# A change to a kernel

A Trainium2 kernel in raw Bass. Each change is traced through the code before it is run; then its result is given, and at the end why.

## The inputs

From the reference program:

~~~python
D_MODEL = 1024
BATCH = 1
SEQ = 2048
DEPTH = 1
HEAD_DIM = 64
N_Q_HEADS = 16
N_KV_HEADS = 4
GROUP = N_Q_HEADS // N_KV_HEADS
ATTN_WIDTH = N_Q_HEADS * HEAD_DIM
KV_WIDTH = N_KV_HEADS * HEAD_DIM
WINDOW = 128
BLOCK = 128
ROT_DIM = HEAD_DIM // 4
ROPE_THETA = 500000.0
NEG_INF = -1e30
LRU_WIDTH = 1024
LRU_BLOCKS = 16
LRU_BLOCK_W = LRU_WIDTH // LRU_BLOCKS
CONV_W = 4
LRU_C = 8.0
MIX_WIDTH = ATTN_WIDTH + LRU_WIDTH
IN_DIM = ATTN_WIDTH + 2 * KV_WIDTH + ATTN_WIDTH + 2 * LRU_WIDTH
SPLITS = tuple(np.cumsum([ATTN_WIDTH, KV_WIDTH, KV_WIDTH, ATTN_WIDTH, LRU_WIDTH]).tolist())
EPS = 1e-6
kernel_name = "hymba_swa_sink_rglru_hybrid"
_drawn_inputs = setup_inputs
def setup_inputs(seed: int = 0) -> dict:
    key = jax.random.key(seed)
    ks = jax.random.split(key, 16)
    f32 = jnp.float32
    x = jax.random.normal(ks[0], (BATCH, SEQ, D_MODEL), f32)
    ln_gain = 1.0 + 0.02 * jax.random.normal(ks[1], (DEPTH, D_MODEL), f32)
    w_in = jax.random.normal(ks[2], (DEPTH, D_MODEL, IN_DIM), f32) * D_MODEL ** -0.5
    sinks = 0.5 * jax.random.normal(ks[3], (DEPTH, N_Q_HEADS), f32)
    conv_w = jax.random.normal(ks[4], (DEPTH, CONV_W, LRU_WIDTH), f32) * CONV_W ** -0.5
    conv_b = 0.02 * jax.random.normal(ks[5], (DEPTH, LRU_WIDTH), f32)
    w_rgate = jax.random.normal(ks[6], (DEPTH, LRU_BLOCKS, LRU_BLOCK_W, LRU_BLOCK_W), f32) * LRU_BLOCK_W ** -0.5
    b_rgate = 0.02 * jax.random.normal(ks[7], (DEPTH, LRU_WIDTH), f32)
    w_igate = jax.random.normal(ks[8], (DEPTH, LRU_BLOCKS, LRU_BLOCK_W, LRU_BLOCK_W), f32) * LRU_BLOCK_W ** -0.5
    b_igate = 0.02 * jax.random.normal(ks[9], (DEPTH, LRU_WIDTH), f32)
    a0 = jax.random.uniform(ks[10], (DEPTH, LRU_WIDTH), f32, 0.9, 0.999)
    sig = a0 ** (1.0 / LRU_C)
    lru_lambda = jnp.log(sig) - jnp.log1p(-sig)
    attn_out_gain = 1.0 + 0.02 * jax.random.normal(ks[11], (DEPTH, ATTN_WIDTH), f32)
    lru_out_gain = 1.0 + 0.02 * jax.random.normal(ks[12], (DEPTH, LRU_WIDTH), f32)
    w_out = jax.random.normal(ks[13], (DEPTH, MIX_WIDTH, D_MODEL), f32) * MIX_WIDTH ** -0.5
    final_gain = 1.0 + 0.02 * jax.random.normal(ks[14], (D_MODEL,), f32)
    return {"x": x, "ln_gain": ln_gain, "w_in": w_in, "sinks": sinks,
            "conv_w": conv_w, "conv_b": conv_b, "w_rgate": w_rgate, "b_rgate": b_rgate,
            "w_igate": w_igate, "b_igate": b_igate, "lru_lambda": lru_lambda,
            "attn_out_gain": attn_out_gain, "lru_out_gain": lru_out_gain,
            "w_out": w_out, "final_gain": final_gain}
def setup_inputs(seed=0):
    import zlib
    import numpy as np
    out = dict(_drawn_inputs(seed))
    spreads = {}
    factors = {'sinks': 8.0,
     'b_rgate': 8.0,
     'b_igate': 8.0,
     'attn_out_gain': 5.649,
     'lru_out_gain': 5.897,
     'final_gain': 2.871}
    for name, (base, spread) in spreads.items():
        noise = np.random.default_rng([zlib.crc32(name.encode()), seed]).standard_normal(out[name].shape)
        drawn = base * np.exp(spread * noise) if base else spread * noise
        out[name] = __import__('jax').numpy.asarray(drawn.astype(out[name].dtype))
    for name, factor in factors.items():
        out[name] = (out[name] * factor).astype(out[name].dtype)
    return out
~~~

## The kernel

This version passes the check below. Parts that the changes do not touch are left out, as marked.

~~~python
from contextlib import ExitStack
import numpy as np
import concourse.bass as bass
from concourse import mybir
F32 = mybir.dt.float32
F32R = mybir.dt.float32r
BF16 = mybir.dt.bfloat16
U8 = mybir.dt.uint8
ALU = mybir.AluOpType
ACT = mybir.ActivationFunctionType
AXX = mybir.AxisListType.X
P = 128
SEQ, D = 2048, 1024
KC = D // P
HD = 64
KV, GQ = 4, 4
BLK = 128
ROT = HD // 4
T = 512
NBLK = T // BLK
NQUART = SEQ // T
NITER = NQUART * KV
LRU_W = 1024
UNITS = LRU_W // P // KV
BW = 64
EPS = 1e-6
# ... lines 27 to 32 stand in the diff
COL_Q, COL_K, COL_V = 0, 1024, 1024 + KV * HD
COL_GA = COL_V + KV * HD
# ... lines 35 to 38 left out
WSLOTS = 3
# ... lines 40 to 49 left out
class Signal:
    def __init__(self, ctx, nc, name, per, unit=1, lead=1, ahead=0):
        self.sem = ctx.enter_context(nc.semaphore(name))
        self.name, self.per, self.unit, self.lead, self.count = name, per, unit, lead, 0
        self.prime = (lead * per - ahead) * unit
        self.ahead = ahead
    def at(self, n, k):
        return self.sem, n * (self.per * self.unit) + (self.lead * self.per + k) * self.unit
    def one(self):
        self.count += 1
        return self.sem, self.unit
    def checked(self, bodies, beyond=0):
        assert self.count == bodies * self.per + self.ahead + beyond, (self.name, self.count, self.per)
def hymba_kernel(nc, x, ln_gain, w_in, sinks, conv_w, conv_b, w_rgate, b_rgate, w_igate, b_igate,
# ... lines 64 to 77 stand in the diff
            return ctx.enter_context(nc.sbuf_tensor(name, shape, dt))
        def sem(name):
            return ctx.enter_context(nc.semaphore(name))
        def signal(name, per, unit=1, ahead=0):
            s = Signal(ctx, nc, name, per, unit, lead=2, ahead=ahead)
            signals.append(s)
# ... lines 84 to 96 stand in the diff
        cap = sb("cap", [P, 2, BLK])
        sink_all = sb("sink_all", [P, KV * GQ])
# ... lines 99 to 105 left out
        k_carry, o_low = kc_ol[0:HD], kc_ol[HD:]
# ... lines 107 to 110 left out
        v_carry = sb("v_carry", [P, KV, HD])
# ... lines 112 to 119 left out
        p_hi_c = sb("p_hi_c", [P, GQ, BLK], F32R)
        p_lo_c = sb("p_lo_c", [P, GQ, BLK], F32R)
# ... lines 122 to 135 stand in the diff
        gw_raw = sb("gw_raw", [P, UNITS, 2, P])
        gw_hi = sb("gw_hi", [P, UNITS, 2, P], F32R)
        gw_lo = sb("gw_lo", [P, UNITS, 2, P], F32R)
        ring = ctx.enter_context(nc.psum_tensor("ring", [P, RING, T], F32))
        ps_s = ctx.enter_context(nc.psum_tensor("ps_s", [P, GQ, 2 * BLK], F32))
        ps_t = ctx.enter_context(nc.psum_tensor("ps_t", [P, GQ, BLK], F32))
        ps_v = ctx.enter_context(nc.psum_tensor("ps_v", [P, GQ, BLK], F32))
        primed = sem("primed")
        consts_in = sem("consts_in")
        zeroed = sem("zeroed")
# ... lines 146 to 151 left out
        pro = [pro_x_in, pro_sq, pro_ms, pro_root, pro_rs, pro_norm, pro_T, pro_hi, pro_lo]
        table_in = sem("table_in")
        settled = sem("settled")
        w_in_dma = [signal(f"w_in_dma{s}", 4 if s == 0 else 3, 16, ahead=2 if s == 0 else 1)
                    for s in range(WSLOTS)]
# ... lines 157 to 162 left out
        x_in = signal("x_in", 1, 16)
        x_sq = signal("x_sq", 1)
        x_ms = signal("x_ms", 1)
        x_root = signal("x_root", 1)
        x_rs = signal("x_rs", 1)
        x_norm = signal("x_norm", 1)
# ... lines 169 to 196 left out
        p_low = signal("p_low", NBLK)
# ... lines 198 to 202 left out
        ya_done = signal("ya_done", NBLK)
        ya_out = signal("ya_out", 1, 16)
        sq_made = signal("sq_made", 4)
        sq_added = signal("sq_added", 4)
        xl_prev = signal("xl_prev", UNITS)
        xl_in = signal("xl_in", UNITS)
        u_conv = signal("u_conv", 3 * UNITS)
        xl_kept = signal("xl_kept", UNITS)
# ... lines 211 to 216 left out
        one_minus = signal("one_minus", UNITS)
# ... lines 218 to 220 left out
        scanned = signal("scanned", UNITS)
        h_kept = signal("h_kept", UNITS)
# ... lines 223 to 229 stand in the diff
        def bank_free(n, r):
            before = (r - RING) % NR
            late = 0 if r >= RING else 1
# ... lines 233 to 239 stand in the diff
                        quarter_start(qp, par)
                    eng.sem_inc(settled, 1)
                    with eng.Fori(0, KV - 1) as g:
# ... lines 243 to 252 stand in the diff
            chan = lambda v: v.rearrange("o (u p) -> p (o u)", p=P)
            sp.dma_start(ident[:, :], identity).then_inc(consts_in, 16)
            sp.dma_start(gain_row[:, :], ln_gain.broadcast_to([P, D])).then_inc(consts_in, 16)
            sp.dma_start(sink_all[:, :], sinks.broadcast_to([P, KV * GQ])).then_inc(consts_in, 16)
            with nc.allow_non_contiguous_dma(reason="per-channel parameters, a few KB once"):
                for i in range(CONV):
                    sp.dma_start(prm[:, :, C_W0 + i], conv_w[0, i:i + 1, :].rearrange(
# ... lines 260 to 268 stand in the diff
                             w_in[0, :, bass.ds(col, P)].rearrange("(k p) c -> p k c", p=P)
                             ).then_inc(*w_in_dma[i % WSLOTS].one())
            def load_next(n, g):
                sp.wait_ge(*w_low.at(n, KVG + 1 - WSLOTS))
# ... lines 273 to 308 left out
                load_next(n, following)
# ... lines 310 to 338 stand in the diff
                pool.wait_ge(*i_x.at(n, u + 1))
                nc.gpsimd.tensor_tensor(ri[u][:, :], ri[u][:, :], hs[u][:, :], ALU.mult
# ... lines 341 to 354 left out
            def sine_q(n, j):
                pool.wait_ge(*q_turn.at(n, 2 * j + 2))
                nc.gpsimd.tensor_tensor(swp[:, :], swp[:, :], sinT[:, :], ALU.mult
                                        ).then_inc(*q_sin.one())
# ... lines 359 to 398 stand in the diff
                m, i = (n, i) if i < NG else (n + 1, i - NG)
                s = i % WSLOTS
                act.wait_ge(*w_in_dma[s].at(m, W_DMA_AT[i]))
# ... lines 402 to 411 left out
            def square_x(n, xin, xsq, free):
                act.wait_ge(*xin)
                act.wait_ge(*free)
                nc.scalar.activation(a2[:, :].bitcast(BF16), xb[:, :], ACT.Square, accum_out=xs[:, 0:1]
                                     ).then_inc(*xsq.one())
# ... lines 417 to 477 left out
            def body(n, g, par, qp, following, nxt_par):
# ... lines 479 to 507 left out
                def lru_in(u):
# ... lines 509 to 517 stand in the diff
                                         ).then_inc(*ring_act.one())
                def high_u(u):
                    act.wait_ge(*u_conv.at(n, 3 * u + 3))
                    act.wait_ge(*ring_ready.at(n, R_I0 + 1 if u else R_I1 + 1 - NR))
# ... lines 522 to 529 stand in the diff
                    act.wait_ge(*ring_ready.at(n, (R_R0, R_R1)[u] + 1))
                    act.wait_ge(*scanned.at(n, u + 1 - UNITS))
                    act.sem_inc(settled, 1)
                    nc.scalar.activation(ra[u][:, :], bank((R_R0, R_R1)[u]), ACT.Tanh, scale=0.5,
                                         bias=prm[:, G, C_BR:C_BR + 1]).then_inc(*ring_act.one())
# ... lines 535 to 547 left out
                    act.sem_inc(settled, 1)
                    nc.scalar.activation(ri[u][:, :], bank((R_I0, R_I1)[u]), ACT.Tanh, scale=0.5,
                                         bias=prm[:, G, C_BI:C_BI + 1]).then_inc(*ring_act.one())
# ... lines 551 to 558 stand in the diff
                act.wait_ge(*ring_ready.at(n, R_I1 + 1 - NR))
                nc.scalar.activation(gw_hi[:, :, :, :], gw_raw[:, :, :, :], ACT.Copy).then_inc(*gw_high.one())
# ... lines 561 to 572 stand in the diff
                root_x(n, x_ms.at(n, 1), x_root)
# ... lines 574 to 622 left out
        def _(dve):
# ... lines 624 to 637 left out
# ... lines 638 to 644 stand in the diff
# ... lines 645 to 659 left out
            def stat_x(sq_in, xms):
                dve.wait_ge(*sq_in)
                nc.vector.tensor_scalar(xs[:, 1:2], xs[:, 0:1], 1.0 / D, EPS, ALU.mult, ALU.add
                                        ).then_inc(*xms.one())
# ... lines 664 to 763 left out
            def body(n, g, par, qp, following, nxt_par):
# ... lines 765 to 807 left out
                def gather_o(b):
# ... lines 809 to 817 left out
                    y = ya[:, :, b * BLK:(b + 1) * BLK]
# ... lines 819 to 827 stand in the diff
                    for i in range(3):
# ... lines 829 to 838 stand in the diff
                    nc.vector.tensor_tensor(u_lo[:, :], cu[u][:, :], f(u_hi[:, :]), ALU.subtract
# ... lines 840 to 846 stand in the diff
                    stt(out=hs[u][:, :], in0=a2[:, :], scalar=1.0, in1=hs[u][:, :], op0=ALU.add,
                        op1=ALU.mult).then_inc(*one_minus.one())
# ... lines 849 to 851 left out
                def lru_scan(u):
                    G = g * UNITS + u
                    dve.wait_ge(*scan_in.at(n, u + 1))
                    dve.wait_ge(*h_kept.at(n, u))
                    dve.wait_ge(*one_minus.at(n, u + 1))
                    nc.vector.tensor_tensor_scan(hs[u][:, :], ra[u][:, :], ri[u][:, :], h_carry[:, G, :],
                                                 ALU.mult, ALU.add).then_inc(*scanned.one())
# ... lines 859 to 865 stand in the diff
                nc.vector.tensor_tensor(gw_lo[:, :, :, :], gw_raw[:, :, :, :], f(gw_hi[:, :, :, :]),
                                        ALU.subtract).then_inc(*gw_low.one())
# ... lines 868 to 878 stand in the diff
# ... lines 879 to 922 left out
        def _(pe):
# ... lines 924 to 954 left out
            def body(n, g, par, qp, following, nxt_par):
                def score(b):
# ... lines 957 to 960 left out
                    for h in range(GQ):
                        for k, st, sp_ in ((k_hi, True, False), (k_lo, False, True)):
# ... lines 963 to 970 stand in the diff
                    last.then_inc(*p_T.one())
# ... lines 972 to 992 left out
                def turn_x():
                    pe.wait_ge(*x_norm.at(n, 1))
                    for half in range(2):
                        pe.wait_ge(*bank_free(n, R_XT0 + half))
                        for k in range(4):
                            c = half * 4 + k
                            last = nc.tensor.transpose(bank(R_XT0 + half)[:, k * P:(k + 1) * P],
                                                       xb[:, c * P:(c + 1) * P], ident[:, :])
                        last.then_inc(*ring_ready.one())
                project(n, XL0, par)
# ... lines 1003 to 1008 stand in the diff
# ... lines 1009 to 1028 left out
            iterations(pe, body)
# ... lines 1030 to 1038 stand in the diff
        def sem(name):
# ... lines 1040 to 1074 stand in the diff
        x_in = [signal(f"x_in_b{s}", 1, 16) for s in range(2)]
        product = signal("product", 2)
        added = signal("added", 4)
        sq_done = signal("sq_done", 2)
        mean = signal("mean", 2)
# ... lines 1080 to 1231 stand in the diff
    inv = np.float32(500000.0) ** (-np.arange(0, ROT, 2, dtype=np.float32) / np.float32(ROT))
# ... lines 1233 to 1264 left out
~~~

## The check

Each version is built for the chip and then run in the instruction-level simulator with its race detector on. The run must end, and the outputs must be finite and agree with the reference within bounds. A version can fail by a data race, a semaphore race, a deadlock, NaN or inf, wrong values, a read of memory that it has not written, or a refusal by the build. The simulator fills memory that was never written with NaN and refuses most reads of bytes that still belong to an earlier tile.

## Change 1, to the kernel above

~~~diff
--- before.py
+++ after.py
@@ -27,6 +27,7 @@
 MIX = 2048
 EC = MIX // P
 NTOK = SEQ // P
+LAG = 4
 CONV = 4
 BIG = 3.0e38
 NEG = -1.0e30
@@ -64,14 +65,25 @@
                  lru_lambda, attn_out_gain, lru_out_gain, w_out, final_gain,
                  rope_cos, rope_sin, first_cap, identity, out):
     y_dram = nc.dram_tensor("y_scratch", (EC, P, SEQ), F32, kind="Internal").ap()
-    sq_dram = nc.dram_tensor("sq_scratch", (P, 2, SEQ), F32, kind="Internal").ap()
     with ExitStack() as top:
-        ident = top.enter_context(nc.sbuf_tensor("ident", [P, P], F32))
+        def sb(name, shape, dt=F32):
+            return top.enter_context(nc.sbuf_tensor(name, shape, dt))
+        ident = sb("ident", [P, P])
+        ones = sb("ones", [P, 1])
+        w_raw = sb("w_raw", [P, WSLOTS, KC * P])
+        egain = sb("egain", [P, EC])
+        acc = sb("acc", [P, 2, 2, T])
+        sums = sb("sums", [P, 2, NTOK + NBLK])
+        shared = (ident, ones, w_raw, egain, acc, sums)
         phase_a(nc, x, ln_gain, w_in, sinks, conv_w, conv_b, w_rgate, b_rgate, w_igate, b_igate,
-                lru_lambda, rope_cos, rope_sin, first_cap, identity, y_dram, sq_dram, ident)
-        phase_b(nc, x, attn_out_gain, lru_out_gain, w_out, final_gain, y_dram, sq_dram, out)
+                lru_lambda, attn_out_gain, lru_out_gain, w_out, rope_cos, rope_sin, first_cap, identity,
+                y_dram, shared)
+        phase_b(nc, x, w_out, final_gain, y_dram, out, shared)
 def phase_a(nc, x, ln_gain, w_in, sinks, conv_w, conv_b, w_rgate, b_rgate, w_igate, b_igate,
-            lru_lambda, rope_cos, rope_sin, first_cap, identity, y_dram, sq_dram, ident):
+            lru_lambda, attn_out_gain, lru_out_gain, w_out, rope_cos, rope_sin, first_cap, identity,
+            y_dram, shared):
+    ident, ones, w_raw_flat, egain, acc, sums = shared
+    w_raw = w_raw_flat[:, :, :].rearrange("p s (k c) -> p s k c", k=KC)
     with ExitStack() as ctx:
         signals = []
         def sb(name, shape, dt=F32):
@@ -84,13 +96,11 @@
             return s
         h_hi = sb("h_hi", [P, 2, KC, T], F32R)
         h_lo = sb("h_lo", [P, 2, KC, T], F32R)
-        w_raw = sb("w_raw", [P, WSLOTS, KC, P])
         w_hi = sb("w_hi", [P, WSLOTS, KC, P], F32R)
         w_lo = sb("w_lo", [P, WSLOTS, KC, P], F32R)
         xb = sb("xb", [P, D])
         gain_row = sb("gain_row", [P, D])
         xs = sb("x_stat", [P, 4])
-        acc = sb("acc", [P, 2, T])
         cosT = sb("cosT", [P, T])
         sinT = sb("sinT", [P, T])
         prev_mask = sb("prev_mask", [P, GQ, BLK], U8)
@@ -122,14 +132,14 @@
         o_sb = sb("o_sb", [P, 2, BLK])
         ya = sb("ya", [P, 2, T])
         sq = sb("sq", [P, T])
-        xl = [sb(f"xl{u}", [P, CONV - 1 + T]) for u in range(UNITS)]
+        xl = sb("xl", [P, CONV - 1 + T])
         cu = [sb(f"cu{u}", [P, T]) for u in range(UNITS)]
         u_hi = sb("u_hi", [P, T], F32R)
         u_lo = sb("u_lo", [P, T], F32R)
         ra = [sb(f"ra{u}", [P, T]) for u in range(UNITS)]
         a2 = sb("a2", [P, T])
         ri = [sb(f"ri{u}", [P, T]) for u in range(UNITS)]
-        gl = [sb(f"gl{u}", [P, T]) for u in range(UNITS)]
+        gl = sb("gl", [P, T])
         hs = [sb(f"hs{u}", [P, T]) for u in range(UNITS)]
         x_carry = sb("x_carry", [P, LRU_W // P, CONV - 1])
         h_carry = sb("h_carry", [P, LRU_W // P, 1])
@@ -223,7 +233,9 @@
         gl_tanh = signal("gl_tanh", UNITS)
         yl_done = signal("yl_done", UNITS)
         yl_out = [signal(f"yl_out{u}", 1, 16) for u in range(UNITS)]
-        acc_out = sem("acc_out")
+        stat_sum = Signal(ctx, nc, "stat_sum", 1)
+        stat_kept = Signal(ctx, nc, "stat_kept", 1)
+        quarterly = [stat_sum, stat_kept]
         acc_zero = sem("acc_zero")
         bank = lambda r: ring[:, r % RING, :]
         f = lambda ap: ap.bitcast(F32)
@@ -233,7 +245,7 @@
             if before in FREED_BY_ACT:
                 return ring_act.at(n, FREED_BY_ACT.index(before) + 1 - late * len(FREED_BY_ACT))
             return ring_dve.at(n, FREED_BY_DVE.index(before) + 1 - late * len(FREED_BY_DVE))
-        def iterations(eng, body, quarter_start=None, quarter_end=None):
+        def iterations(eng, body, quarter_start=None):
             with eng.Fori(0, NQUART // 2) as qp:
                 for par in range(2):
                     if quarter_start:
@@ -243,10 +255,7 @@
                         body(qp * (2 * KV) + (g + par * KV), g, par, qp, g + 1, par)
                     eng.sem_inc(settled, 1)
                     body(qp * (2 * KV) + (KV - 1 + par * KV), KV - 1, par, qp, 0, 1 - par)
-                    if quarter_end:
-                        quarter_end(qp, par)
-                        eng.sem_inc(settled, 1)
-        N_CONST = 12
+        N_CONST = 14
         block = ctx.enter_context(nc.Block())
         @block.sync
         def _(sp):
@@ -260,9 +269,12 @@
                         "o (u p) -> p (o u)", p=P)).then_inc(consts_in, 16)
                 for col, v in ((C_CB, conv_b), (C_BR, b_rgate), (C_BI, b_igate), (C_LAM, lru_lambda)):
                     sp.dma_start(prm[:, :, col], chan(v)).then_inc(consts_in, 16)
+                for i, v in enumerate((attn_out_gain, lru_out_gain)):
+                    sp.dma_start(egain[:, i * (EC // 2):(i + 1) * (EC // 2)],
+                                 v.rearrange("o (e p) -> p (o e)", p=P)).then_inc(consts_in, 16)
             sp.dma_start(cap[:, :, :], first_cap).then_inc(consts_in, 16)
             sp.wait_ge(primed, 1)
-            sp.wait_ge(zeroed, 7)
+            sp.wait_ge(zeroed, 9)
             def load_group(n, i, col):
                 sp.wait_ge(*w_low.at(n, i + 1 - WSLOTS))
                 sp.dma_start(w_raw[:, i % WSLOTS, :, :],
@@ -310,29 +322,28 @@
             iterations(sp, body)
             for s in range(WSLOTS):
                 sp.wait_ge(*w_low.at(NITER, s + 1 - WSLOTS))
-                sp.sem_inc(w_in_dma[s].sem, w_in_dma[s].per * 16)
+                sp.dma_start(w_raw_flat[:, s, :], w_out[0, s * P:(s + 1) * P, :]).then_inc(w_in_dma[s].sem, 16)
         @block.gpsimd
         def _(pool):
-            for s in signals + pro:
+            for s in signals + quarterly + pro:
                 pool.sem_inc(s.sem, s.prime)
             pool.sem_inc(primed, 1)
-            for ap in (k_carry, v_carry[:, :, :], x_carry[:, :, :], h_carry[:, :, :], gw_raw[:, :, :, :]):
+            for ap in (k_carry, v_carry[:, :, :], x_carry[:, :, :], h_carry[:, :, :], gw_raw[:, :, :, :],
+                       acc[:, :, :, :]):
                 nc.gpsimd.memset(ap, 0.0).then_inc(zeroed, 1)
-            nc.gpsimd.memset(acc[:, :, :], 0.0).then_inc(acc_zero, 1)
-            pool.wait_ge(acc_zero, 1)
-            pool.dma_start(sq_dram[:, :, 0:T], acc[:, :, :]).then_inc(acc_out, 16)
+            nc.gpsimd.memset(ones[:, :], 1.0).then_inc(zeroed, 1)
             def quarter_start(qp, par):
                 q = qp * 2 + par
-                pool.wait_ge(acc_out, q * 16 + 16)
+                pool.wait_ge(*stat_sum.at(q, 0))
                 pool.sem_inc(settled, 1)
-                nc.gpsimd.memset(acc[:, :, :], 0.0).then_inc(acc_zero, 1)
-                pool.wait_ge(acc_zero, q + 2)
-            def add_square(n, i, y, which, ready):
+                nc.gpsimd.memset(acc[:, par, :, :], 0.0).then_inc(acc_zero, 1)
+                pool.wait_ge(acc_zero, q + 1)
+            def add_square(n, par, i, y, which, ready):
                 pool.wait_ge(*ready)
                 pool.wait_ge(*sq_added.at(n, i))
                 nc.gpsimd.tensor_tensor(sq[:, :], y, y, ALU.mult).then_inc(*sq_made.one())
                 pool.wait_ge(*sq_made.at(n, i + 1))
-                nc.gpsimd.tensor_tensor(acc[:, which, :], acc[:, which, :], sq[:, :], ALU.add
+                nc.gpsimd.tensor_tensor(acc[:, par, which, :], acc[:, par, which, :], sq[:, :], ALU.add
                                         ).then_inc(*sq_added.one())
             def lru_tail(n, u):
                 pool.wait_ge(*root.at(n, u + 1))
@@ -359,40 +370,33 @@
             def body(n, g, par, qp, following, nxt_par):
                 lru_tail(n, 0)
                 lru_tail(n, 1)
-                lru_gate(n, 0)
+                lru_gate(n, par, 0)
                 p_current(n, 0)
                 p_current(n, 1)
                 if nxt_par != par:
                     pool.wait_ge(table_in, (qp * 2 + par + 2) * 32)
                 sine_k(n)
                 p_current(n, 2)
-                lru_gate(n, 1)
+                lru_gate(n, par, 1)
                 sine_q(n, 0)
                 p_current(n, 3)
                 sine_q(n, 1)
-                attention_squares(n)
-            def attention_squares(n):
+                attention_squares(n, par)
+            def attention_squares(n, par):
                 pool.wait_ge(*ya_done.at(n, NBLK))
                 for j in range(2):
-                    add_square(n, 2 + j, ya[:, j, :], 0, ya_done.at(n, NBLK))
-            def lru_gate(n, u):
+                    add_square(n, par, 2 + j, ya[:, j, :], 0, ya_done.at(n, NBLK))
+            def lru_gate(n, par, u):
                 pool.wait_ge(*h_kept.at(n, u + 1))
                 pool.wait_ge(*ring_dve.at(n, FREED_BY_DVE.index((R_GL0, R_GL1)[u]) + 1))
-                nc.gpsimd.tensor_tensor(hs[u][:, :], hs[u][:, :], gl[u][:, :], ALU.mult
+                nc.gpsimd.tensor_tensor(hs[u][:, :], hs[u][:, :], gl[:, :], ALU.mult
                                         ).then_inc(*yl_done.one())
-                add_square(n, u, hs[u][:, :], 1, yl_done.at(n, u + 1))
-            def quarter_end(qp, par):
-                n0 = qp * (2 * KV) + (par + 1) * KV
-                q = qp * 2 + par
-                pool.wait_ge(*sq_added.at(n0, 0))
-                pool.sem_inc(settled, 1)
-                pool.dma_start(sq_dram[:, :, bass.ds(q * T, T)], acc[:, :, :]).then_inc(acc_out, 16)
+                add_square(n, par, u, hs[u][:, :], 1, yl_done.at(n, u + 1))
             pool.wait_ge(table_in, 32)
             sine_k(-1)
             sine_q(-1, 0)
             sine_q(-1, 1)
-            iterations(pool, body, quarter_start, quarter_end)
-            pool.wait_ge(acc_out, NQUART * 16 + 16)
+            iterations(pool, body, quarter_start)
         @block.scalar
         def _(act):
             def split_w(n, i):
@@ -509,9 +513,9 @@
                     r = (R_XL0, R_XL1)[u]
                     G = g * UNITS + u
                     act.wait_ge(*ring_ready.at(n, r + 1))
-                    act.wait_ge(*xl_kept.at(n, u + 1 - UNITS))
+                    act.wait_ge(*xl_kept.at(n, u))
                     act.wait_ge(*i_x.at(n, u + 1 - UNITS))
-                    nc.scalar.activation(xl[u][:, CONV - 1:], bank(r), ACT.Copy).then_inc(*xl_in.one())
+                    nc.scalar.activation(xl[:, CONV - 1:], bank(r), ACT.Copy).then_inc(*xl_in.one())
                     act.sem_inc(settled, 1)
                     nc.scalar.activation(cu[u][:, :], bank(r), ACT.Identity,
                                          scale=prm[:, G, C_W3:C_W3 + 1], bias=prm[:, G, C_CB:C_CB + 1]
@@ -522,8 +526,8 @@
                     nc.scalar.activation(u_hi[:, :], cu[u][:, :], ACT.Copy).then_inc(*u_high.one())
                 def gate_l(u):
                     act.wait_ge(*ring_ready.at(n, (R_GL0, R_GL1)[u] + 1))
-                    act.wait_ge(*yl_done.at(n, u + 1 - UNITS))
-                    nc.scalar.activation(gl[u][:, :], bank((R_GL0, R_GL1)[u]), ACT.Tanh, scale=0.5
+                    act.wait_ge(*yl_done.at(n, u))
+                    nc.scalar.activation(gl[:, :], bank((R_GL0, R_GL1)[u]), ACT.Tanh, scale=0.5
                                          ).then_inc(*gl_tanh.one())
                 def decays(u):
                     G = g * UNITS + u
@@ -551,8 +555,6 @@
                 def lru_root(u):
                     act.wait_ge(*one_minus.at(n, u + 1))
                     nc.scalar.activation(hs[u][:, :], hs[u][:, :], ACT.Sqrt).then_inc(*root.one())
-                act.wait_ge(*one_minus.at(n, 0))
-                square_x(n, x_in.at(n, 1), x_sq, x_norm.at(n, 0))
                 lru_in(0)
                 split_w(n, GA0)
                 act.wait_ge(*gw_dma.at(n, 4))
@@ -561,12 +563,14 @@
                 high_u(0)
                 gate_l(0)
                 split_w(n, GA1)
+                act.wait_ge(*one_minus.at(n, 0))
+                square_x(n, x_in.at(n, 1), x_sq, x_norm.at(n, 0))
                 lru_in(1)
                 s_copy(0)
                 decays(0)
+                high_u(1)
                 split_w(n, GL1)
                 s_exp(0)
-                high_u(1)
                 gate_a(0)
                 decays(1)
                 s_copy(1)
@@ -638,7 +642,7 @@
             nc.vector.tensor_scalar(prev_mask[:, :, :], cap[:, 0, :].unsqueeze(1).broadcast_to([P, GQ, BLK]),
                                     0.0, None, ALU.is_lt).then_inc(zeroed, 1)
             nc.vector.tensor_scalar(col(C_T1), col(C_LAM), -1.0, None, ALU.mult).then_inc(zeroed, 1)
-            dve.wait_ge(zeroed, 7)
+            dve.wait_ge(zeroed, 9)
             done(nc.vector.tensor_tensor(col(C_T0), col(C_LAM), col(C_T1), ALU.min))
             dve.wait_ge(prm_act, 1)
             done(nc.vector.tensor_scalar(col(C_T0), col(C_T1), 1.0, None, ALU.add))
@@ -819,9 +823,9 @@
                     nc.vector.tensor_tensor(y, y, o_sb[:, :, :], ALU.mult).then_inc(*ya_done.one())
                 def conv(u):
                     G = g * UNITS + u
-                    dve.wait_ge(*u_conv.at(n, 3 * u + 3 - 3 * UNITS))
-                    dve.wait_ge(*xl_kept.at(n, u + 1 - UNITS))
-                    nc.vector.tensor_scalar(xl[u][:, 0:CONV - 1], x_carry[:, G, :], 1.0, None, ALU.mult
+                    dve.wait_ge(*u_conv.at(n, 3 * u))
+                    dve.wait_ge(*xl_kept.at(n, u))
+                    nc.vector.tensor_scalar(xl[:, 0:CONV - 1], x_carry[:, G, :], 1.0, None, ALU.mult
                                             ).then_inc(*xl_prev.one())
                     dve.wait_ge(*xl_prev.at(n, u + 1))
                     dve.wait_ge(*ring_act.at(n, FREED_BY_ACT.index((R_XL0, R_XL1)[u]) + 1))
@@ -829,10 +833,10 @@
                         tap = 2 - i
                         if i:
                             dve.wait_ge(*u_conv.at(n, 3 * u + i))
-                        stt(out=cu[u][:, :], in0=xl[u][:, tap:tap + T],
+                        stt(out=cu[u][:, :], in0=xl[:, tap:tap + T],
                             scalar=prm[:, G, C_W0 + tap:C_W0 + tap + 1], in1=cu[u][:, :], op0=ALU.mult,
                             op1=ALU.add).then_inc(*u_conv.one())
-                    nc.vector.tensor_scalar(x_carry[:, G, :], xl[u][:, T:], 1.0, None, ALU.mult
+                    nc.vector.tensor_scalar(x_carry[:, G, :], xl[:, T:], 1.0, None, ALU.mult
                                             ).then_inc(*xl_kept.one())
                 def low_u(u):
                     dve.wait_ge(*u_high.at(n, u + 1))
@@ -840,7 +844,7 @@
                                             ).then_inc(*u_low.one())
                 def silu_l(u):
                     dve.wait_ge(*gl_tanh.at(n, u + 1))
-                    stt(out=gl[u][:, :], in0=gl[u][:, :], scalar=1.0, in1=bank((R_GL0, R_GL1)[u]),
+                    stt(out=gl[:, :], in0=gl[:, :], scalar=1.0, in1=bank((R_GL0, R_GL1)[u]),
                         op0=ALU.add, op1=ALU.mult).then_inc(*ring_dve.one())
                 def lru_mid(u):
                     dve.wait_ge(*decay.at(n, 3 * u + 3))
@@ -859,7 +863,6 @@
                     dve.wait_ge(*scanned.at(n, u + 1))
                     nc.vector.tensor_scalar(h_carry[:, G, :], hs[u][:, T - 1:], 1.0, None, ALU.mult
                                             ).then_inc(*h_kept.one())
-                stat_x(x_sq.at(n, 1), x_ms)
                 conv(0)
                 split_w(n, GA0)
                 dve.wait_ge(*gw_high.at(n, 1))
@@ -868,11 +871,19 @@
                 low_u(0)
                 silu_l(0)
                 split_w(n, GA1)
+                stat_x(x_sq.at(n, 1), x_ms)
                 conv(1)
                 softmax_a(0)
+                if nxt_par != par:
+                    q = qp * 2 + par
+                    dve.wait_ge(*stat_sum.at(q, 1))
+                    dve.sem_inc(settled, 1)
+                    nc.vector.tensor_scalar(sums[:, :, bass.ds(q * NBLK, NBLK)],
+                                            ps_t[:, 0, 0:2 * NBLK].rearrange("p (w b) -> p w b", w=2), 1.0, None,
+                                            ALU.mult).then_inc(*stat_kept.one())
+                low_u(1)
                 lru_mid(0)
                 split_w(n, GL1)
-                low_u(1)
                 softmax_b(0)
                 silu_a(0)
                 lru_mid(1)
@@ -963,8 +974,19 @@
                             last = mm(ps_s[:, h, :], q_st[:, h, b * BLK:(b + 1) * BLK],
                                       k[:, b * BLK:(b + 2) * BLK], start=st, stop=sp_)
                     last.then_inc(*scores.one())
+                def sum_squares():
+                    pe.wait_ge(*sq_added.at(n, 0))
+                    pe.wait_ge(*p_low.at(n, 0))
+                    for which in range(2):
+                        for b in range(NBLK):
+                            i = which * NBLK + b
+                            last = mm(ps_t[:, 0, i:i + 1], acc[:, 1 - par, which, b * BLK:(b + 1) * BLK],
+                                      ones[:, :], start=True, stop=True)
+                    last.then_inc(*stat_sum.one())
                 def turn_p(b):
                     pe.wait_ge(*p_norm.at(n, b + 1))
+                    if b == 0 and nxt_par != par:
+                        pe.wait_ge(*stat_kept.at(qp * 2 + par, 1))
                     pe.wait_ge(*p_low.at(n, b))
                     for h in range(GQ):
                         last = nc.tensor.transpose(ps_t[:, h, :], s_sb[:, b % 2, h, :], ident[:, :])
@@ -1003,6 +1025,8 @@
                 project(n, GL0, par)
                 project(n, XL1, par)
                 score(0)
+                if nxt_par != par:
+                    sum_squares()
                 gates(0)
                 project(n, GA0, par)
                 gates(1)
@@ -1030,9 +1054,12 @@
         for sig in signals:
             if sig is not s_cap:
                 sig.checked(4, WSLOTS if sig in (w_high, w_low) else 0)
+        for sig in quarterly:
+            sig.checked(2)
         for sig in pro:
             sig.checked(1)
-def phase_b(nc, x, attn_out_gain, lru_out_gain, w_out, final_gain, y_dram, sq_dram, out):
+def phase_b(nc, x, w_out, final_gain, y_dram, out, shared):
+    ident, ones, wo_raw, egain, acc_sq, sums = shared
     with ExitStack() as ctx:
         def sb(name, shape, dt=F32):
             return ctx.enter_context(nc.sbuf_tensor(name, shape, dt))
@@ -1040,35 +1067,30 @@
             return ctx.enter_context(nc.semaphore(name))
         wo_hi = sb("wo_hi", [P, EC, D], F32R)
         wo_lo = sb("wo_lo", [P, EC, D], F32R)
-        wo_raw = sb("wo_raw", [P, 2, D])
         y_raw = sb("y_raw", [P, EC, P])
         y_hi = sb("y_hi", [P, 2, EC, P], F32R)
         y_lo = sb("y_lo", [P, 2, EC, P], F32R)
-        sqs = sb("sqs", [P, 2, SEQ])
         res = sb("res", [P, 2, D])
         fgain = sb("fgain", [P, D])
         junk = sb("junk_b", [P, D], BF16)
-        egain = sb("egain", [P, EC])
-        ones = sb("ones", [P, 1])
         rms = sb("rms", [P, 2, NTOK])
         stat = sb("stat", [P, 2, 4])
         acc = ctx.enter_context(nc.psum_tensor("acc_b", [P, 2, 2, 2, D // 2], F32))
-        stat_ps = acc[:, 1, 0, 0, 0:2 * NTOK]
+        stat_ps = acc[:, 1, 0, 0, 0:2 * NBLK]
         signals = []
         def signal(name, per, unit=1):
             s = Signal(ctx, nc, name, per, unit)
             signals.append(s)
             return s
         primed = sem("primed_b")
-        consts_in = sem("consts_in_b")
-        ones_set = sem("ones_set")
+        fgain_in = sem("fgain_in")
         stat_done = sem("stat_done")
         rms_step = sem("rms_step")
         rms_root = sem("rms_root")
         settled = sem("settled_b")
-        wo_in = [signal(f"wo_in{s}", 1, 16) for s in range(2)]
-        wo_high = signal("wo_high", 2)
-        wo_low = signal("wo_low", 2)
+        wo_in = [signal(f"wo_in{s}", 1, 16) for s in range(WSLOTS)]
+        wo_high = signal("wo_high", 1)
+        wo_low = signal("wo_low", 1)
         y_in = signal("y_in", 2, 16)
         y_high = signal("y_high", 2)
         y_low = signal("y_low", 2)
@@ -1080,152 +1102,190 @@
         rooted = signal("rooted", 2)
         recip = signal("recip", 2)
         normed = signal("normed", 2)
+        res_free = [signal(f"res_free{s}", 1) for s in range(2)]
         stored = [Signal(ctx, nc, f"stored{s}", 1, 16, lead=0) for s in range(2)]
         f = lambda ap: ap.bitcast(F32)
-        N_CONST = 4
+        STEPS = NTOK // 2
+        TURNS = EC // WSLOTS
+        at_step = lambda m, s: bass.ds(m * (2 * P) + s * P, P)
         block = ctx.enter_context(nc.Block())
-        def store(pool, m, s):
-            pool.wait_ge(*normed.at(m, s + 1))
-            pool.sem_inc(settled, 1)
-            pool.dma_start(out[0, bass.ds(m * (2 * P) + s * P, P), :], res[:, s, :]
-                         ).then_inc(*stored[s].one())
         @block.sync
         def _(sp):
-            with nc.allow_non_contiguous_dma(reason="per-channel gains, once"):
-                for i, v in enumerate((attn_out_gain, lru_out_gain)):
-                    sp.dma_start(egain[:, i * (EC // 2):(i + 1) * (EC // 2)],
-                                 v.rearrange("o (e p) -> p (o e)", p=P)).then_inc(consts_in, 16)
-            sp.dma_start(sqs[:, :, :], sq_dram).then_inc(consts_in, 16)
+            sp.wait_ge(primed, 1)
+            def load_y(m, s):
+                sp.wait_ge(*y_low.at(m, s))
+                sp.dma_start(y_raw[:, :, :], y_dram[:, :, at_step(m, s)].rearrange("e p t -> p e t")
+                             ).then_inc(*y_in.one())
+            def load_x(m, s):
+                sp.wait_ge(*res_free[s].at(m, 0))
+                sp.dma_start(res[:, s, :], x[0, at_step(m, s), :]).then_inc(*x_in[s].one())
+            def load_w(i, s):
+                sp.wait_ge(*wo_low.at(i * WSLOTS + (s - WSLOTS), 1))
+                sp.dma_start(wo_raw[:, s, :], w_out[0, bass.ds(i * (WSLOTS * P) + s * P, P), :]
+                             ).then_inc(*wo_in[s].one())
+            load_y(0, 0)
+            load_y(0, 1)
+            with sp.Fori(1, TURNS) as i:
+                for s in range(WSLOTS):
+                    load_w(i, s)
+            for s in range(EC - TURNS * WSLOTS):
+                load_w(TURNS, s)
+            for s in range(2):
+                load_x(0, s)
             sp.dma_start(fgain[:, :], final_gain.rearrange("(o d) -> o d", o=1).broadcast_to([P, D])
-                         ).then_inc(consts_in, 16)
-            sp.wait_ge(primed, 1)
-            with sp.Fori(0, EC // 2) as i:
+                         ).then_inc(fgain_in, 16)
+            with sp.Fori(1, STEPS) as m:
                 for s in range(2):
-                    sp.wait_ge(*wo_low.at(i, s - 1))
-                    sp.dma_start(wo_raw[:, s, :], w_out[0, bass.ds(i * (2 * P) + s * P, P), :]
-                                 ).then_inc(*wo_in[s].one())
-            with sp.Fori(0, NTOK // 2) as m:
-                for s in range(2):
-                    sp.wait_ge(*y_low.at(m, s))
-                    sp.dma_start(y_raw[:, :, :], y_dram[:, :, bass.ds(m * (2 * P) + s * P, P)].rearrange(
-                        "e p t -> p e t")).then_inc(*y_in.one())
-                    sp.wait_ge(*stored[s].at(m, 0))
-                    sp.dma_start(res[:, s, :], x[0, bass.ds(m * (2 * P) + s * P, P), :]
-                                 ).then_inc(*x_in[s].one())
-            sp.wait_ge(*y_low.at(NTOK // 2, 0))
+                    load_y(m, s)
+                    load_x(m, s)
+            sp.wait_ge(*y_low.at(STEPS, 0))
             sp.sem_inc(y_in.sem, 16)
         @block.gpsimd
         def _(pool):
             for s in signals:
                 pool.sem_inc(s.sem, s.prime)
             pool.sem_inc(primed, 1)
-            nc.gpsimd.memset(ones[:, :], 1.0).then_inc(ones_set, 1)
-            with pool.Fori(0, NTOK // 2) as m:
+            with pool.Fori(0, STEPS) as m:
                 for s in range(2):
-                    store(pool, m, s)
-            for s in range(2):
-                pool.wait_ge(*stored[s].at(NTOK // 2, 0))
+                    pool.wait_ge(*normed.at(m, s + 1))
+                    pool.sem_inc(settled, 1)
+                    pool.dma_start(out[0, at_step(m, s), :], res[:, s, :]).then_inc(*stored[s].one())
+                    pool.wait_ge(*stored[s].at(m, 1))
+                    pool.sem_inc(res_free[s].sem, 1)
         @block.scalar
         def _(act):
             act.wait_ge(primed, 1)
-            act.wait_ge(consts_in, N_CONST * 16)
-            with act.Fori(0, EC // 2) as i:
-                for s in range(2):
-                    e = i * 2 + s
-                    act.wait_ge(*wo_in[s].at(i, 1))
-                    act.sem_inc(settled, 1)
-                    nc.scalar.activation(wo_hi[:, e, :], wo_raw[:, s, :], ACT.Copy,
-                                         scale=egain[:, bass.ds(e, 1)]).then_inc(*wo_high.one())
-            act.wait_ge(rms_step, 2)
-            nc.scalar.activation(rms[:, :, :], rms[:, :, :], ACT.Sqrt).then_inc(rms_root, 1)
             def high_y(m, s):
                 act.wait_ge(*y_in.at(m, s + 1))
                 act.wait_ge(*product.at(m, s - 1))
                 nc.scalar.activation(y_hi[:, s, :, :], y_raw[:, :, :], ACT.Copy).then_inc(*y_high.one())
+            def high_w(i, s):
+                e = i * WSLOTS + s
+                act.wait_ge(*wo_in[s].at(i, 0))
+                act.sem_inc(settled, 1)
+                nc.scalar.activation(wo_hi[:, e, :] if type(e) is int else
+                                     wo_hi[:, bass.ds(e, 1), :].rearrange("p o d -> p (o d)"),
+                                     wo_raw[:, s, :], ACT.Copy, scale=egain[:, bass.ds(e, 1)]
+                                     ).then_inc(*wo_high.one())
+            def mean_square(m, s):
+                act.wait_ge(*added.at(m, 2 * s + 2))
+                nc.scalar.activation(junk[:, :], res[:, s, :], ACT.Square, accum_out=stat[:, s, 0:1]
+                                     ).then_inc(*sq_done.one())
+                act.wait_ge(*mean.at(m, s + 1))
+                nc.scalar.activation(stat[:, s, 2:3], stat[:, s, 1:2], ACT.Sqrt).then_inc(*rooted.one())
             high_y(0, 0)
-            with act.Fori(0, NTOK // 2) as m:
+            for s in range(WSLOTS):
+                high_w(0, s)
+            high_y(0, 1)
+            with act.Fori(1, TURNS) as i:
+                for s in range(WSLOTS):
+                    high_w(i, s)
+            for s in range(EC - TURNS * WSLOTS):
+                high_w(TURNS, s)
+            act.wait_ge(rms_step, 2)
+            nc.scalar.activation(rms[:, :, :], rms[:, :, :], ACT.Sqrt).then_inc(rms_root, 1)
+            high_y(1, 0)
+            mean_square(0, 0)
+            mean_square(0, 1)
+            with act.Fori(1, STEPS) as m:
                 for s in range(2):
-                    if s == 0:
-                        high_y(m, 1)
-                    else:
-                        high_y(m + 1, 0)
-                    act.wait_ge(*added.at(m, 2 * s + 2))
-                    nc.scalar.activation(junk[:, :], res[:, s, :], ACT.Square, accum_out=stat[:, s, 0:1]
-                                         ).then_inc(*sq_done.one())
-                    act.wait_ge(*mean.at(m, s + 1))
-                    nc.scalar.activation(stat[:, s, 2:3], stat[:, s, 1:2], ACT.Sqrt).then_inc(*rooted.one())
+                    high_y(m + s, 1 - s)
+                    mean_square(m, s)
         @block.vector
         def _(dve):
             stt = nc.vector.scalar_tensor_tensor
             dve.wait_ge(primed, 1)
-            dve.wait_ge(consts_in, N_CONST * 16)
-            with dve.Fori(0, EC // 2) as i:
-                for s in range(2):
-                    e = i * 2 + s
-                    dve.wait_ge(*wo_high.at(i, s + 1))
-                    stt(out=wo_lo[:, e, :], in0=wo_raw[:, s, :], scalar=egain[:, bass.ds(e, 1)],
-                        in1=f(wo_hi[:, e, :]), op0=ALU.mult, op1=ALU.subtract).then_inc(*wo_low.one())
-            dve.wait_ge(stat_done, 1)
-            st = stat_ps.rearrange("p (g t) -> p g t", g=2)
-            for g, k in ((0, 4.0), (1, 16.0)):
-                nc.vector.tensor_scalar(rms[:, g, :], st[:, g, :], 1.0 / 1024, k * EPS, ALU.mult, ALU.add
-                                        ).then_inc(rms_step, 1)
-            dve.wait_ge(rms_root, 1)
-            nc.vector.reciprocal(rms[:, :, :], rms[:, :, :]).then_inc(rms_step, 1)
-            dve.wait_ge(rms_step, 3)
             def low_y(m, s):
                 dve.wait_ge(*y_high.at(m, s + 1))
                 nc.vector.tensor_tensor(y_lo[:, s, :, :], y_raw[:, :, :], f(y_hi[:, s, :, :]), ALU.subtract
                                         ).then_inc(*y_low.one())
+            def low_w(i, s):
+                e = i * WSLOTS + s
+                dve.wait_ge(*wo_high.at(e, 1))
+                at = lambda w: w[:, bass.ds(e, 1), :].rearrange("p o d -> p (o d)")
+                stt(out=at(wo_lo), in0=wo_raw[:, s, :], scalar=egain[:, bass.ds(e, 1)],
+                    in1=f(at(wo_hi)), op0=ALU.mult, op1=ALU.subtract).then_inc(*wo_low.one())
+            def finish(m, s):
+                dve.wait_ge(*product.at(m, s + 1))
+                dve.wait_ge(*x_in[s].at(m, 1))
+                r = res[:, s, :].rearrange("p (h c) -> p h c", h=2)
+                for g in range(2):
+                    if g:
+                        dve.wait_ge(*added.at(m, 2 * s + 1))
+                    stt(out=r, in0=acc[:, s, g, :, :], scalar=rms[:, g, bass.ds(m * 2 + s, 1)], in1=r,
+                        op0=ALU.mult, op1=ALU.add).then_inc(*added.one())
+                dve.wait_ge(*sq_done.at(m, s + 1))
+                nc.vector.tensor_scalar(stat[:, s, 1:2], stat[:, s, 0:1], 1.0 / D, EPS, ALU.mult, ALU.add
+                                        ).then_inc(*mean.one())
+                dve.wait_ge(*rooted.at(m, s + 1))
+                nc.vector.reciprocal(stat[:, s, 3:4], stat[:, s, 2:3]).then_inc(*recip.one())
+                dve.wait_ge(*recip.at(m, s + 1))
+                stt(out=res[:, s, :], in0=res[:, s, :], scalar=stat[:, s, 3:4], in1=fgain[:, :],
+                    op0=ALU.mult, op1=ALU.mult).then_inc(*normed.one())
+            dve.wait_ge(stat_done, 1)
+            nc.vector.tensor_scalar(sums[:, :, NTOK:], stat_ps.rearrange("p (g t) -> p g t", g=2), 1.0, None,
+                                    ALU.mult).then_inc(rms_step, 1)
             low_y(0, 0)
-            with dve.Fori(0, NTOK // 2) as m:
+            for s in range(WSLOTS):
+                low_w(0, s)
+            low_y(0, 1)
+            with dve.Fori(1, TURNS) as i:
+                for s in range(WSLOTS):
+                    low_w(i, s)
+            for s in range(EC - TURNS * WSLOTS):
+                low_w(TURNS, s)
+            dve.wait_ge(rms_step, 1)
+            for g, k in ((0, 4.0), (1, 16.0)):
+                nc.vector.tensor_scalar(rms[:, g, :], sums[:, g, NBLK:], 1.0 / 1024, k * EPS, ALU.mult, ALU.add
+                                        ).then_inc(rms_step, 1)
+            dve.wait_ge(rms_root, 1)
+            nc.vector.reciprocal(rms[:, :, :], rms[:, :, :]).then_inc(rms_step, 1)
+            dve.wait_ge(rms_step, 4)
+            dve.wait_ge(fgain_in, 16)
+            low_y(1, 0)
+            finish(0, 0)
+            finish(0, 1)
+            with dve.Fori(1, STEPS) as m:
                 for s in range(2):
-                    if s == 0:
-                        low_y(m, 1)
-                    else:
-                        low_y(m + 1, 0)
-                    dve.wait_ge(*product.at(m, s + 1))
-                    dve.wait_ge(*x_in[s].at(m, 1))
-                    r = res[:, s, :].rearrange("p (h c) -> p h c", h=2)
-                    for g in range(2):
-                        if g:
-                            dve.wait_ge(*added.at(m, 2 * s + 1))
-                        stt(out=r, in0=acc[:, s, g, :, :], scalar=rms[:, g, bass.ds(m * 2 + s, 1)], in1=r,
-                            op0=ALU.mult, op1=ALU.add).then_inc(*added.one())
-                    dve.wait_ge(*sq_done.at(m, s + 1))
-                    nc.vector.tensor_scalar(stat[:, s, 1:2], stat[:, s, 0:1], 1.0 / D, EPS, ALU.mult, ALU.add
-                                            ).then_inc(*mean.one())
-                    dve.wait_ge(*rooted.at(m, s + 1))
-                    nc.vector.reciprocal(stat[:, s, 3:4], stat[:, s, 2:3]).then_inc(*recip.one())
-                    dve.wait_ge(*recip.at(m, s + 1))
-                    stt(out=res[:, s, :], in0=res[:, s, :], scalar=stat[:, s, 3:4], in1=fgain[:, :],
-                        op0=ALU.mult, op1=ALU.mult).then_inc(*normed.one())
+                    low_y(m + s, 1 - s)
+                    finish(m, s)
         @block.tensor
         def _(pe):
-            pe.wait_ge(consts_in, N_CONST * 16)
-            pe.wait_ge(ones_set, 1)
             for g in range(2):
-                for t in range(NTOK):
-                    last = nc.tensor.matmul(stat_ps[:, g * NTOK + t:g * NTOK + t + 1],
-                                            sqs[:, g, t * P:(t + 1) * P], ones[:, :], start=True, stop=True)
+                for t in range(NBLK):
+                    last = nc.tensor.matmul(stat_ps[:, g * NBLK + t:g * NBLK + t + 1],
+                                            acc_sq[:, (NQUART - 1) % 2, g, t * P:(t + 1) * P], ones[:, :],
+                                            start=True, stop=True)
             last.then_inc(stat_done, 1)
-            pe.wait_ge(rms_step, 2)
             pe.wait_ge(primed, 1)
-            with pe.Fori(0, NTOK // 2) as m:
+            def chunk(s, e):
+                g = e // (EC // 2)
+                for j, (y, w) in enumerate(((y_hi, wo_hi), (y_hi, wo_lo), (y_lo, wo_hi))):
+                    for h in range(2):
+                        last = nc.tensor.matmul(acc[:, s, g, h, :], y[:, s, e, :],
+                                                w[:, e, h * (D // 2):(h + 1) * (D // 2)],
+                                                start=(e % (EC // 2) == 0 and j == 0),
+                                                stop=(e % (EC // 2) == EC // 2 - 1 and j == 2))
+                return last
+            pe.wait_ge(*y_low.at(0, 1))
+            for e in range(EC + LAG):
+                if e < EC:
+                    pe.wait_ge(*wo_low.at(e, 1))
+                    last = chunk(0, e)
+                    if e == EC - 1:
+                        last.then_inc(*product.one())
+                if e == LAG:
+                    pe.wait_ge(*y_low.at(0, 2))
+                    pe.wait_ge(rms_step, 1)
+                if e >= LAG:
+                    last = chunk(1, e - LAG)
+            last.then_inc(*product.one())
+            with pe.Fori(1, STEPS) as m:
                 for s in range(2):
                     pe.wait_ge(*y_low.at(m, s + 1))
                     pe.wait_ge(*added.at(m, 2 * s + 2 - 4))
                     for e in range(EC):
-                        if s == 0:
-                            pe.wait_ge(*wo_low.at(e // 2, e % 2 + 1))
-                        g = e // (EC // 2)
-                        for j, (y, w) in enumerate(((y_hi, wo_hi), (y_hi, wo_lo), (y_lo, wo_hi))):
-                            for h in range(2):
-                                last = nc.tensor.matmul(
-                                    acc[:, s, g, h, :], y[:, s, e, :],
-                                    w[:, e, h * (D // 2):(h + 1) * (D // 2)],
-                                    start=(e % (EC // 2) == 0 and j == 0),
-                                    stop=(e % (EC // 2) == EC // 2 - 1 and j == 2))
+                        last = chunk(s, e)
                     last.then_inc(*product.one())
 def rope_tables():
     half = ROT // 2
~~~

### Trace

1. Hunks, in order.
 - `LAG = 4` is new.
 - The kernel head drops `sq_dram` and shares `ident, ones, w_raw, egain, acc, sums` between the phases.
 - `xl` and `gl` become single buffers. `acc` becomes [P,2,2,T], indexed by quarter parity.
 - `acc_out` gives way to `stat_sum`/`stat_kept` (lead 1). `quarter_end` goes. N_CONST goes 12 to 14 and `zeroed` goes 7 to 9.
 - SP ends phase A by loading `w_out` rows into `w_raw`.
 - Pool clears and adds squares by `par`.
 - ACT moves `square_x` and `high_u(1)`. DVE moves `stat_x` and `low_u(1)` and evacuates `ps_t` into `sums`. PE gains `sum_squares`.
 - Phase B: three weight slots, `wo_high`/`wo_low` per 1, `res_free`, a peeled first step with `LAG`, and `rms_step` now counted from the sums copy.

2. Constants. Two `egain` DMAs are added to `consts_in`, and 12+2=14. Pool memsets are the five old ones, `acc` and `ones`, so 7; DVE adds two to `zeroed`: 9. Both waits agree.

3. Single `xl`. Can ACT overwrite it while a tap of the other unit reads it? `lru_in(1)` waits `xl_kept.at(n, 1)`, and ACT has already run `high_u(0)`, which waits `u_conv.at(n, 3)`, all three taps of unit 0. For unit 0 of the next body, `high_u(1)` waited u_conv 6. The carry columns 0:3 are rewritten by DVE behind `u_conv.at(n, 3 * u)` and `xl_kept.at(n, u)`. Closed.

4. Single `gl`. `gate_l(u)` waits `yl_done.at(n, u)`, Pool's last read of it. Could `gate_l(1)` deadlock? Pool reaches `lru_gate(n, par, 0)` after `lru_tail(n, 1)`, which needs `root.at(n, 2)`, so on ACT `lru_root(1)` has to come ahead of `gate_l(1)`. Those ACT calls are left out, so no finding is taken from this.

5. Moved ACT and DVE calls. `square_x` uses `a2` as scratch behind `one_minus.at(n, 0)`, the last read of the earlier body, and ahead of `decays(0)` on the same ACT queue. `stat_x` comes after `split_w(n, GA1)` on DVE, as `square_x` does on ACT. `high_u(1)` needs conv(1), earlier on DVE, and `gates(0)` on PE, which needs unit 0's low part, not unit 1's. `low_u(1)` follows it. No cycle shows in these.

6. Quarter sums.
 - With q=0, par=0: PE in the last body reads `acc[:, 1]`, which is zero; the eight columns go to `sums[:, :, 0:4]`, a dummy.
 - With q=1: `acc[:, 0]` (quarter 0) goes to 4:8. With q=3: quarter 2 goes to 12:16. Phase B puts quarter 3 at 16:20, and `sums[:, g, NBLK:]` takes 4:20. The indices agree.
 - Pool clears parity `par` of quarter q after `stat_sum.at(q, 0)` = q+1: prime 1 plus q sums. Sum number q−1 read parity 1−par(q−1) = par(q), so the clear is ordered.
 - PE waits `sq_added.at(n, 0)`, all squares of earlier bodies.
 - `checked(2)`: two emissions, one per par. Agrees.

7. `ps_t` reuse. PE waits `p_low.at(n, 0)`, then writes eight columns, each start and stop. DVE reads after `stat_sum.at(q, 1)`. `turn_p(0)` waits `stat_kept.at(q, 1)`. On PE, `score(0)` comes before `sum_squares`, so DVE's `softmax_a(0)` ahead of its wait can finish. Closed.

8. Weight hand-over. SP loads `w_out` slot s behind `w_low.at(NITER, s + 1 - WSLOTS)`, in place of the old bare increment. `high_w(0, s)` waits `wo_in[s].at(0, 0)` = 16, which is only the prime, so landing depends on phase A's trailing `split_w` waits. Their table `W_DMA_AT` is left out; no finding. Later trips: i=1 needs 32 = prime 16 + one load; the last, i=5, needs 96 = 16+80. `load_w(i, s)` waits `wo_low` = e−1 with prime 1, meaning e−2 chunks are lowered, so chunk e−3 is done. Slot reuse is ordered.

9. Space in phase B, bytes per partition: wo_hi+wo_lo 131072, y_raw 8192, y_hi+y_lo 32768, res 8192, fgain 4096, junk 2048, rms 128, stat 32; shared ident 512, ones 4, w_raw 12288, egain 64, acc 8192, sums 160. Total 207748, against about 208 KiB (212992) by the Trainium skill's SBUF page. Fits.

10. `y` and `res` in the peeled step. `high_y(0, 1)` waits y_in.at(0,2); SP loads it after `low_y(0,0)`. `high_y(1, 0)` needs product.at(1,-1)=3, the first product, which PE gives at e=15. `load_x(m, s)` waits `res_free[s].at(m, 0)` = m+1: prime 1 plus m stores confirmed. PE's `chunk(1, ...)` overwrites `stat_ps` only after `rms_step` 1, the sums copy. Closed.

11. `rms_step`. DVE increments, in order: the `sums[:, :, NTOK:]` copy gives 1; `rms[:, 0, :]` (g=0) gives 2; `rms[:, 1, :]` (g=1) gives 3; the reciprocal gives 4, after `dve.wait_ge(rms_root, 1)`. DVE's own closing wait is `dve.wait_ge(rms_step, 4)`, which fits this count. ACT has `act.wait_ge(rms_step, 2)` and then `nc.scalar.activation(rms[:, :, :], rms[:, :, :], ACT.Sqrt)`. In the old text the two mean steps were increments 1 and 2, so 2 covered both. With the copy counted first, 2 covers only g=0.

12. Does anything else order ACT's square root after the g=1 write? ACT's last wait before it is `wo_in[0].at(5, 0)`, a DMA that depends on `wo_low` of chunk 12, which DVE lowers before either mean step. The later `y_in` and `added` waits come after the square root. DVE writes `rms[:, 1, :]` with no wait between it and the g=0 step. So ACT reads and writes `rms[:, 1, :]` while DVE's write of the same 64 bytes per partition is unordered with it. The engines run unsynchronised except through semaphores, as the Trainium skill's architecture page says. If ACT came first it would also read unwritten bytes.

13. Weighing. The missing order on `rms[:, 1, :]` is in straight-line code and is there on every schedule; a race detector should report it before any value can be judged. NaN or wrong LRU scaling would be the secondary sign. The open points of steps 4 and 8 rest on lines not printed. The forecast is a data race between DVE's second mean step and ACT's square root in phase B.

Verdict before the run: it fails with a data race (chance of passing: 4 in 100).

### Result

The version failed with a data race.

~~~text
RaceCondition: Single-core race (core 0)
READ(rms) without proper synchronization with prior op WRITE(rms) which is DVE instruction #1842, but this READ is only synchronized with DVE instructions through #1841.
Prior Instruction I-7135 : DVE TensorScalarPtr out=[dt.float32@rms_set+16:[[32, 128], [1, 16]]] in=[dt.float32@sums_set+24:[[40, 128], [1, 16]], 0.0009765625, 0.000016] op0=AluOpType.mult reverse0=False op1=AluOpType.add reverse1=False apply_transpose=False is_tensor_scalar_addr=False is_scalar_tensor_tensor=False is_tensor_tensor_scan=False negate_second_output=False  update:S[rms_step]++1
Current Instruction I-6996 : ACT Activation wait:S[rms_step]>=2 out=[dt.float32@rms_set:[[32, 128], [1, 32]]] in=[dt.float32@rms_set:[[32, 128], [1, 32]], 0, 1, 0] func=ActivationFunctionType.Sqrt  update:S[rms_root]++1
~~~

## Trying a fix

Steps 11 and 12 found this fault. The prior instruction, DVE #1842 with bias 0.000016, is the g=1 mean step, `rms_step` increment 3; ACT's Sqrt waits for 2, which covers DVE only through #1841, the g=0 step. The wait has to count 3.

~~~diff
--- before.py
+++ after.py
@@ -1183,5 +1183,5 @@
             for s in range(EC - TURNS * WSLOTS):
                 high_w(TURNS, s)
-            act.wait_ge(rms_step, 2)
+            act.wait_ge(rms_step, 3)
             nc.scalar.activation(rms[:, :, :], rms[:, :, :], ACT.Sqrt).then_inc(rms_root, 1)
             high_y(1, 0)
~~~

With 3, both mean steps have landed before the square root reads `rms`. DVE gives increments 1 to 3 before its own wait for `rms_root`, so no cycle arises, and the waits for 1 and 4 keep their counts. The race stopped the run early in phase B, so a later fault in the peeled step or the `res_free` stores could still show. Phase A ran through, which speaks for the open points of steps 4 and 8. Chance of passing: 77 in 100.

The patched version passed the check.

The patched version passed, so the run, which was not on a chip, confirms that this one wait was the fault that failed the check. The patch cures it: ACT's square root now starts after both mean steps. It gives up nothing of the change and adds no order beyond what the read of `rms` needs. The other printed waits on `rms_step`, for 1 and for 4, already fit the count.

## Why change 1 failed

The engines run in parallel, and only semaphores order one against another. A wait for a count on a semaphore that one engine raises in order covers the increments up to that count and none after. Before the change no copy counted on `rms_step`, so the two mean steps were its first two increments and ACT's wait for 2 covered both. On a chip nothing orders the pair, so the square root could take or leave stale g=1 values. How often is not run.

The trace in hindsight. The forecast before the run was right, by the true cause. Step 11 decided it with its count of the increments against ACT's wait. Step 12 closed the other orders: `wo_in[0].at(5, 0)` is 96, fed by a load that needs chunks 0 to 12 lowered, all before the mean steps.

Recounted and in agreement: 9 for `zeroed`, 14 constants, sums columns 4 to 20, 207748 bytes.

Steps 4 and 8 rested on left-out lines (the ACT call order and `W_DMA_AT`) and said so. The patched version keeps both and passed, so neither the deadlock over `gl` nor a race on the handed-over weights showed in the simulator.

To carry over. When a change adds an increment ahead of existing ones on a bare counting semaphore, recount every waiter on every engine; here DVE's wait became 4 while ACT's stayed at 2.
